# A change to a kernel

A Trainium2 kernel in Tile. Each change is traced through the code before it is run; then its result is given, and at the end why.

## The inputs

From the reference program:

~~~python
D_MODEL = 1024
BATCH = 1
SEQ = 512
DEPTH = 2
CHUNK = 64
Q_BLOCK = 128
EPS = 1e-6
ROPE_THETA = 10000.0
SB_HEAD_DIM = 64
SB_WIDTH = D_MODEL // 2
SB_HEADS = SB_WIDTH // SB_HEAD_DIM
DF_HEAD_DIM = 64
DF_WIDTH = D_MODEL - SB_WIDTH
DF_HEADS = DF_WIDTH // (2 * DF_HEAD_DIM)
MIX_WIDTH = SB_WIDTH + DF_WIDTH
PROJ_WIDTH = 3 * SB_WIDTH + 3 * DF_WIDTH
D_FF = 4 * D_MODEL
kernel_name = "hybrid_stickbreak_diffattn_sqrelu"
_drawn_inputs = setup_inputs
def setup_inputs(seed: int = 0) -> dict:
    key = jax.random.key(seed)
    ks = jax.random.split(key, 14)
    f32 = jnp.float32
    out_scale = (2.0 * DEPTH) ** -0.5
    x = jax.random.normal(ks[0], (BATCH, SEQ, D_MODEL), f32)
    w_in = jax.random.normal(ks[1], (DEPTH, D_MODEL, PROJ_WIDTH), f32) * D_MODEL ** -0.5
    w_o = jax.random.normal(ks[2], (DEPTH, MIX_WIDTH, D_MODEL), f32) * (MIX_WIDTH ** -0.5) * out_scale
    attn_norm = 1.0 + 0.02 * jax.random.normal(ks[3], (DEPTH, D_MODEL), f32)
    subln_norm = 1.0 + 0.02 * jax.random.normal(ks[4], (DEPTH, 2 * DF_HEAD_DIM), f32)
    lam_q1 = 0.1 * jax.random.normal(ks[5], (DEPTH, DF_HEAD_DIM), f32)
    lam_k1 = 0.1 * jax.random.normal(ks[6], (DEPTH, DF_HEAD_DIM), f32)
    lam_q2 = 0.1 * jax.random.normal(ks[7], (DEPTH, DF_HEAD_DIM), f32)
    lam_k2 = 0.1 * jax.random.normal(ks[8], (DEPTH, DF_HEAD_DIM), f32)
    mlp_norm = 1.0 + 0.02 * jax.random.normal(ks[9], (DEPTH, D_MODEL), f32)
    w_ff1 = jax.random.normal(ks[10], (DEPTH, D_MODEL, D_FF), f32) * D_MODEL ** -0.5
    w_ff2 = jax.random.normal(ks[11], (DEPTH, D_FF, D_MODEL), f32) * (D_FF ** -0.5) * out_scale
    final_norm = 1.0 + 0.02 * jax.random.normal(ks[12], (D_MODEL,), f32)
    return {"x": x, "w_in": w_in, "w_o": w_o, "attn_norm": attn_norm,
            "subln_norm": subln_norm, "lam_q1": lam_q1, "lam_k1": lam_k1,
            "lam_q2": lam_q2, "lam_k2": lam_k2, "mlp_norm": mlp_norm,
            "w_ff1": w_ff1, "w_ff2": w_ff2, "final_norm": final_norm}
def setup_inputs(seed=0):
    import zlib
    import numpy as np
    out = dict(_drawn_inputs(seed))
    spreads = {}
    factors = {'attn_norm': 4.3, 'subln_norm': 8.0, 'mlp_norm': 3.566, 'final_norm': 2.888}
    for name, (base, spread) in spreads.items():
        noise = np.random.default_rng([zlib.crc32(name.encode()), seed]).standard_normal(out[name].shape)
        drawn = base * np.exp(spread * noise) if base else spread * noise
        out[name] = __import__('jax').numpy.asarray(drawn.astype(out[name].dtype))
    for name, factor in factors.items():
        out[name] = (out[name] * factor).astype(out[name].dtype)
    return out
~~~

## The kernel

This version passes the check below. Parts that the changes do not touch are left out, as marked.

~~~python
import math
from contextlib import ExitStack
import concourse.bass as bass
import concourse.tile as tile
from concourse import mybir
from concourse.masks import make_identity
from concourse._compat import with_exitstack
F32 = mybir.dt.float32
F32R = mybir.dt.float32r
BF16 = mybir.dt.bfloat16
AF = mybir.ActivationFunctionType
ALU = mybir.AluOpType
AX = mybir.AxisListType
PSUM = bass.MemoryType.PSUM
P = 128
S = 512
D = 1024
L = 2
FF = 4096
KC = D // P
FC = FF // P
GROUPS = 4
GP = FC // GROUPS // 2
EPS = 1e-6
SCALE = 0.125
NEG = -1.0e30
MMC = 0.000422
ORDER = ("d0", "w0", "d1", "d2", "d3", "s0", "u0", "s1", "s2", "s3", "u2")
LAG2, LAG3, KSB = 2, 3, 8
MTB = 1
TB = 6
WARM = 8
RA, RB = (24, 26), (32, 31)
MAN = ()
APART = (("s", 0, 1), ("s", 3, 0), ("s", 3, 1))
_CTX = {}
DLY_R, DLY_D, DLY_S, DLY_Q = 3.5, 10.2, 9.0, 6.0
TAIL, ATT, DENSE, CAP = 6.0, 53.0, 145.0, 0.1
FORMS = ("11", "x3", "x2", "21", "x1", "x4", "22")
FORMS2 = ("11", "x3", "21", "x2", "x1", "x4", "22")
SIDE = {"11": 0, "x4": 1, "21": 2, "x1": 3, "x3": 4, "x2": 5, "22": 6}
HOME = {"11": 0, "x1": 0, "x3": 1, "x2": 1, "x4": 1, "22": 2, "21": 2}
CHAIN = {"11": "X", "x2": "X", "x1": "X", "22": "X", "x3": "V", "x4": "V", "21": "Y"}
SUMS = {"11": (1, 0), "x3": (0, 1), "x2": (0, 0), "21": (1, 0), "x1": (0, 1), "x4": (0, 0), "22": (1, 1)}
QUADS = ("11", "12", "22", "21")
SBQ, SBK, SBV, DFQ, DFK, DFV = (i * 512 for i in range(6))
def _unit_list():
    units = []
    def qk(l, cq, ck, b):
        units.append(("p", l, cq + b * P))
        units.append(("p", l, ck + b * P))
    for l in range(L):
        for item in ORDER:
            b = int(item[1])
            if item[0] == "d":
                units.append(("x", l, b, 0))
                units.append(("x", l, b, 1))
            elif item[0] == "s":
                qk(l, SBQ, SBK, b)
            elif item[0] == "w":
                units.extend(("w", l, part) for part in range(4))
            else:
                units.extend(("v", l, SBV + b * P, half) for half in range(2))
        for half in (1, 0):
            for j in range(4):
                units.append(("o", l, half, j))
        for g in range(GROUPS):
            if g == 0:
                units.extend(("1", l, f) for f in range(2 * GP))
            else:
                units.extend(("s", l, g, j, form) for j in range(2) for form in FORMS)
            for form in FORMS2:
                for c in range(GP // 2):
                    units.append(("f", l, g, form, c))
    return units
_UNITS = _unit_list()
_INDEX = {u: i for i, u in enumerate(_UNITS)}
_RING = [i for i, u in enumerate(_UNITS) if u[0] not in "fs"]
_SLOT = {u: n for n, u in enumerate(_RING)}
_QUAD = [(l, g, q, c) for l in range(L) for g in range(GROUPS) for c in range(GP // 2) for q in QUADS]
_FIRST = [(l, g, j, q) for l in range(L) for g in range(1, GROUPS) for j in range(2) for q in QUADS]
class _Weights:
    def __init__(self, nc, dram, rawp, splp):
        self.nc, self.dram, self.rawp = nc, dram, rawp
        self.loaded = self.split = self.used = self.turn = 0
        self.raw, self.tiles, self.home, self.then = {}, {}, {}, {}
        self.depth = 3
        self.limit = len(_RING) // L
        self.eager = False
        self.pools = [splp]
        self.owner = {}
        self.rest_of = {}
    def load(self, n):
        while self.loaded < min(n, self.limit):
            i = _RING[self.loaded]
            t = self.rawp.tile([P, 1024], F32, tag="raw", name=f"raw{i}")
            self.nc.sync.dma_start(t, self.dram[self.loaded])
            self.raw[i] = t
            self.loaded += 1
    def round(self, o, src):
        if self.eager:
            return self.nc.vector.tensor_copy(o, src)
        return self.nc.scalar.activation(o, src, AF.Copy)
    def split_part(self, i, a, b):
        nc = self.nc
        if i not in self.tiles and i in self.home:
            self.tiles[i] = self.home[i]
        if i not in self.tiles:
            k = self.spot(i)
            self.owner[k] = i
            self.turn = k + 1
            hi = self.pools[k // 2].tile([P, 1024], F32R, tag="whi", name=f"whi{i}")
            lo = self.pools[k // 2].tile([P, 1024], F32R, tag="wlo", name=f"wlo{i}")
            self.tiles[i] = (hi, lo)
        hi, lo = self.tiles[i]
        raw = self.first if (i, b) == (0, P) else self.raw[i]
        h = self.round(hi[:, a:b], raw[:, a:b])
        self.last = h, nc.vector.tensor_tensor(
            out=lo[:, a:b], in0=raw[:, a:b], in1=hi[:, a:b].bitcast(F32), op=ALU.subtract)
    def spot(self, i):
        n = 2 * len(self.pools) if _UNITS[i][0] in "1fs" else 2
        return self.turn % n if self.turn < n else 0
    def do_split(self, n, ahead=None):
        while self.split < min(n, len(_UNITS)):
            i = self.split
            kind = _UNITS[i][0]
            if ahead is not None and i > ahead and self.owner.get(self.spot(i), -1) >= ahead:
                break
            if kind not in "fs":
                self.load(_SLOT[i] + 1)
            self.split_part(i, 0, 1024)
            self.rest_of[i] = self.last[1]
            self.split += 1
            if kind not in "fs":
                self.load(_SLOT[i] + self.depth)
            for fn in self.then.pop(i, ()):
                fn()
    def next(self, kind, alone=False):
        i = self.used
        assert _UNITS[i][0] in kind
        self.used += 1
        if i > 0 and not alone:
            self.do_split(i + 2 * len(self.pools), i)
        return self.tiles.pop(i)
@with_exitstack
def trunk(ctx, tc, opened, xT, w, w2, w1, gfin, lamv, cos, sin, out):
    nc = tc.nc
    cp = ctx.enter_context(tc.tile_pool(name="cp", bufs=1))
    wraw = ctx.enter_context(tc.tile_pool(name="wraw", bufs=3))
    wspl = ctx.enter_context(tc.tile_pool(name="wspl", bufs=2))
    ps = ctx.enter_context(tc.tile_pool(name="ps", bufs=2, space=PSUM))
    dp = ctx.enter_context(tc.tile_pool(name="dp", bufs=1, space=bass.MemoryType.DRAM))
# ... lines 153 to 155 left out
    def bank(tag, name):
        if tag == "any":
            tag = ("mm", "s", "s", "mm", "s")[turn[0] % 5]
            turn[0] += 1
        ring[0] += tag == "s"
        return ps.tile([P, 512], F32, tag=tag, name=name, bufs=banks[tag])
    if MAN:
        ctx.enter_context(tc.manual_schedule(engines={getattr(mybir.EngineType, e) for e in MAN}))
    W = _Weights(nc, w, wraw, wspl)
    cp.tile([P, 32], F32, tag="lead", name="lead")
    begin = cp.tile([P, 192], F32, tag="begin", name="begin")
    g_all, W.first = begin[:, 0:64], begin[:, 64:192]
    x = cp.tile([P, KC, S], F32, tag="x", name="x")
    h_hi = cp.tile([P, KC, S], F32R, tag="h_hi", name="h_hi")
    h_lo = cp.tile([P, KC, S], F32R, tag="h_lo", name="h_lo")
    norms = cp.tile([P, 2, S], F32, tag="norms", name="norms")
    ssq, rbc = norms[:, 0, :], norms[:, 1, :]
    waves = cp.tile([P, 2, S], F32, tag="waves", name="waves")
    cos_t, sin_t = waves[:, 0, :], waves[:, 1, :]
    edge = cp.tile([P, S], F32, tag="edge", name="edge")
    ident = edge[:, 384:512]
    lam_sm = cp.tile([P, L, 2], F32, tag="lamsm", name="lam_sm")
    lam_ex = cp.tile([P, L, 2], F32, tag="lamex", name="lam_ex")
    raws = [wraw.tile([P, 1024], F32, tag="raw", name=f"raw{i}") for i in range(2)]
    nc.scalar.dma_start(begin, opened)
    nc.scalar.dma_start(raws[0][:, P : 4 * P], w[0][:, P : 4 * P])
    for c in range(KC):
        nc.sync.dma_start(x[:, c, :], xT[c])
        if c % 2 == 0:
            for i in range(c < 4, 2):
                nc.sync.dma_start(raws[i][:, c * P : (c + 2) * P], w[i][:, c * P : (c + 2) * P])
    W.raw = dict(enumerate(raws))
    W.loaded = 2
    W.load(3)
    make_identity(nc, ident)
    mhalf = cp.tile([P, 4], F32, tag="mhalf", name="mhalf")
    nc.vector.memset(mhalf, -0.5)
    nc.gpsimd.memset(edge[:, 0:384], 0.0)
    prime = cp.tile([P, 1], F32, tag="prime", name="prime")
    nc.scalar.activation(prime, mhalf[:, 0:1], AF.Exp)
    zeros = edge.bitcast(BF16)
    pw = bank("t", "warm")
    for _ in range(WARM):
        nc.tensor.matmul(pw, zeros[:, 0:128], zeros[:, 128:640], start=True, stop=True)
    def gcol(which, l, c):
        i = {"attn": l * 8, "mlp": 16 + l * 8, "final": 32, "sub": 40 + l}[which] + c
        return g_all[:, i : i + 1]
    nlam = cp.tile([P, L], F32, tag="nlam", name="nlam")
    gsub = cp.tile([P, L], F32, tag="gsub", name="gsub")
    rcol = cp.tile([P, 4], F32, tag="rcol", name="rcol")
    ms = cp.tile([P, 4], F32, tag="ms", name="ms")
    mean = cp.tile([P, 4], F32, tag="mean", name="mean")
    r2 = cp.tile([P, 4], F32, tag="r2", name="r2")
    fin = cp.tile([P, 24], F32, tag="fin", name="fin")
    cp.tile([P, 24], F32, tag="trail", name="trail")
    def split(hi, lo, src):
        a = nc.scalar.activation(hi, src, AF.Copy)
        nc.vector.tensor_tensor(out=lo, in0=src, in1=hi.bitcast(F32), op=ALU.subtract)
        return a
    def split_less(hi, lo, src):
        a = nc.scalar.activation(hi, src, AF.Copy, scale=-1.0)
        nc.vector.scalar_tensor_tensor(
            out=lo, in0=src, scalar=-1.0, in1=hi.bitcast(F32), op0=ALU.mult, op1=ALU.subtract)
        return a
    def make_h(c, g):
        a = nc.scalar.activation(h_hi[:, c, :], x[:, c, :], AF.Copy, scale=g)
        return a, nc.vector.scalar_tensor_tensor(
            out=h_lo[:, c, :], in0=x[:, c, :], scalar=g, in1=h_hi[:, c, :].bitcast(F32),
            op0=ALU.mult, op1=ALU.subtract)
    def add_sq(c, first, sqt, eng=nc.gpsimd):
        if first:
            return nc.scalar.activation(ssq, x[:, c, :], AF.Square), None
        sq = sqt("sq")
        s = nc.scalar.activation(sq, x[:, c, :], AF.Square)
        return s, eng.tensor_tensor(out=ssq, in0=ssq, in1=sq, op=ALU.add)
    def behind(a, b):
        tc.add_manual_dep(a.ins, b.ins.name, mybir.DependencyInfo(
            mybir.DependencyClass.NoSync, mybir.DependencyReason.DATA), reason="order")
    W.behind = behind
    def rms_a(src, inv_n, col, name, floor=None, last=None):
        pt = bank("t" if floor is None else "s", "rs_" + name)
        for j in range(4):
            turned = nc.tensor.transpose(pt[:, j * P : (j + 1) * P], src[:, j * P : (j + 1) * P], ident)
            if last is not None:
                behind(turned, last)
        nc.vector.tensor_reduce(out=ms, in_=pt.rearrange("p (j f) -> p j f", j=4), axis=AX.X, op=ALU.add)
        if floor is None:
            nc.vector.tensor_scalar(out=ms, in0=ms, scalar1=inv_n, scalar2=EPS, op0=ALU.mult, op1=ALU.add)
        else:
            nc.vector.scalar_tensor_tensor(
                out=ms, in0=ms, scalar=inv_n, in1=floor, op0=ALU.mult, op1=ALU.add)
        nc.gpsimd.tensor_tensor(out=col, in0=ms, in1=mhalf, op=ALU.pow)
    def rms_square(src, name):
        pt = bank("t", "rs_" + name)
        for j in range(4):
            nc.tensor.transpose(pt[:, j * P : (j + 1) * P], src[:, j * P : (j + 1) * P], ident)
        nc.vector.tensor_reduce(out=mean, in_=pt.rearrange("p (j f) -> p j f", j=4), axis=AX.X, op=ALU.add)
        nc.vector.tensor_scalar(out=mean, in0=mean, scalar1=1.0 / D, scalar2=EPS, op0=ALU.mult, op1=ALU.add)
        nc.vector.reciprocal(r2, mean)
    def rms_b(bc, name, col, tag="t"):
        pt = bank(tag, "rb_" + name)
        for j in range(4):
            nc.tensor.transpose(pt[:, j * P : (j + 1) * P], col[:, j : j + 1].to_broadcast([P, P]), ident)
        nc.scalar.copy(bc, pt)
    def three(pt, a, b, first, last, goes_on=False):
        ah, al = a
        bh, bl = b
        return (
            nc.tensor.matmul(pt, ah, bh, start=first, stop=False, skip_group_check=goes_on),
            nc.tensor.matmul(pt, ah, bl, start=False, stop=False, skip_group_check=goes_on),
            nc.tensor.matmul(pt, al, bh, start=False, stop=last, skip_group_check=goes_on))
    def hpair(c):
        return h_hi[:, c, :], h_lo[:, c, :]
    def wpair(u, c, n=P):
        return u[0][:, c * n : (c + 1) * n], u[1][:, c * n : (c + 1) * n]
    def block(name, tag="mm"):
        pt = bank(tag, name)
        u = W.next("px" if name[0] == "p" else "1")
        for c in range(KC):
            three(pt, wpair(u, c), hpair(c), c == 0, c == KC - 1)
            yield pt if c == KC - 1 else None
    def constants(a2):
        nc.sync.dma_start(cos_t, cos)
        nc.sync.dma_start(sin_t, sin)
        lam_in = a2.tile([P, L * 4 * 64], F32, tag="t", name="lam_in", bufs=TB)
        nc.sync.dma_start(lam_in, lamv.partition_broadcast(P))
        lam4 = lam_in.rearrange("p (l j d) -> p l j d", l=L, j=4)
        lam_pr = a2.tile([P, L, 2, 128], F32, tag="t", name="lam_pr", bufs=TB)[:, :, :, 0:64]
# ... lines 284 to 294 left out
    for l in range(L):
        with ExitStack() as actx:
            am = actx.enter_context(tc.tile_pool(name=f"am{l}", bufs=1))
            ap_ = actx.enter_context(tc.tile_pool(name=f"at{l}", bufs=1))
            a2 = actx.enter_context(tc.tile_pool(name=f"a2{l}", bufs=2))
            a3 = actx.enter_context(tc.tile_pool(name=f"a3{l}", bufs=2))
            md_hi = am.tile([P, 4, S], F32R, tag="mdh", name=f"mdh{l}")
            md_lo = ap_.tile([P, 4, S], F32R, tag="mdl", name=f"mdl{l}")
            vs = ap_.tile([P, 4, 8, P], F32R, tag="vs", name=f"vs{l}")
            vd_hi = ap_.tile([P, 4, 512], F32R, tag="vdh", name=f"vdh{l}")
            vd_lo = ap_.tile([P, 4, 512], F32R, tag="vdl", name=f"vdl{l}")
            ms_hi, ms_lo = vd_hi, vd_lo
            turned_ = ap_.tile([P, 2816], F32R, tag="turned", name=f"turned{l}")
# ... lines 308 to 311 left out
            def tt(name):
                return a2.tile([P, S], F32, tag="t", name=name, bufs=TB)
            def parts(name):
                return a2.tile([P, 2, 2, S], F32R, tag="hl", name=name)
# ... lines 316 to 368 left out
            def evict_v(pt, b, half):
                for n in range(2):
                    tb = 2 * half + n
                    src, r = pt[:, 256 * n : 256 * n + 256], rcol[:, tb : tb + 1]
                    hi, lo = (vs[:, tb, 2 * b : 2 * b + 4, a : a + 64] for a in (0, 64))
                    src = src.rearrange("p (h e) -> p h e", h=4)
                    nc.scalar.activation(hi, src, AF.Copy, scale=r)
                    nc.vector.scalar_tensor_tensor(
                        out=lo, in0=src, scalar=r, in1=hi.bitcast(F32), op0=ALU.mult, op1=ALU.subtract)
                if half == 1:
                    for i in (b, b + 1):
                        ready[("vs", i)] = clock[0] + 2.5
# ... lines 381 to 420 left out
            def defer(delay, fn):
                later.append((clock[0] + delay, fn))
                later.sort(key=lambda e: e[0])
            def stack_tiles(kind, b, which):
                nm = f"{l}{kind}{b}{which}"
                if which == "k":
                    pair = a2.tile([P, 2, 2, S], F32R, tag="stk", name="st" + nm)
                    out = [pair[:, 0], pair[:, 1], pair]
                else:
                    out = [a2.tile([P, 2, S], F32R, tag="stq", name="st" + nm)]
                stacks[(kind, b, which)] = out
                return out
            def move(dst, src):
                nc.sync.dma_start(dst.bitcast(F32), src.bitcast(F32))
# ... lines 435 to 443 left out
                def stack():
                    st = stack_tiles(kind, b, which)
                    for m in range(2):
                        r = slice(64 * m, 64 * m + 64)
                        if which == "q":
                            move(st[0][:, m, :], hl[r, :, :])
                        else:
                            for half in range(2):
                                move(st[half][:, m, :], hl[r, half, :].unsqueeze(1).to_broadcast([64, 2, S]))
# ... lines 453 to 483 left out
            def scores(pt, st, m, i):
                wp = P * (i + 1)
                q = st["q"][0]
                k, kl, pair = st["k"]
                qs = slice(i * P, (i + 1) * P)
                if i == 0:
                    both = pt[:, 0:256].rearrange("p (a k) -> p a k", a=2)
                    nc.tensor.matmul(both, q[:, m, qs], pair[:, :, m, 0:P], start=True, stop=True)
                    return
                nc.tensor.matmul(pt[:, 0:wp], q[:, m, qs], k[:, m, 0:wp], start=True, stop=False)
                nc.tensor.matmul(pt[:, 0:wp], q[:, m, qs], kl[:, m, 0:wp], start=False, stop=True)
            def s1_sb(u):
# ... lines 496 to 498 left out
                for i in (2 * half, 2 * half + 1):
# ... lines 500 to 503 left out
                    keep = a2.tile([P, S], F32, tag="ks", name="keep" + nm, bufs=KSB)
                    sig = a2.tile([P, S], F32, tag="ks", name="sig" + nm, bufs=KSB)
                    C = a3.tile([P, S + 1], F32, tag="C", name="C" + nm)
# ... lines 507 to 520 left out
            def s1_df(u):
# ... lines 522 to 524 left out
                if half == 0:
                    tops[b] = a3.tile([P, 4], F32, tag="top", name=f"top{l}{b}", bufs=3)
                top = tops[b]
                for i in (2 * half, 2 * half + 1):
                    wd = P * (i + 1)
                    nm = f"{l}d{b}{i}"
                    sm = a3.tile([P, 5], F32, tag="sm", name="sm" + nm, bufs=4)
# ... lines 532 to 534 left out
                    for m in range(2):
                        pt = bank("s", f"S{nm}{m}") if both is None else both[:, 256 * m : 256 * m + 256]
                        scores(pt, st, m, i)
                        p = a2.tile([P, S], F32, tag="ks", name=f"p{nm}{m}", bufs=KSB)
# ... lines 539 to 573 left out
            def table(fn, last):
                a = nc.scalar.activation(prime, mhalf[:, 0:1], fn)
                behind(a, last)
# ... lines 577 to 594 left out
            def s3(u, parts_):
# ... lines 596 to 626 left out
                if kind == "s":
                    if m == 0:
                        heads[("mt", b)] = a2.tile([P, S], F32, tag="mt", name=f"mt{l}{b}", bufs=MTB)
# ... lines 630 to 635 left out
                else:
                    os_ = a2.tile([P, S], F32, tag="mt", name=f"os{l}{b}", bufs=MTB)
# ... lines 638 to 640 left out
                    rc = a3.tile([P, 4], F32, tag="rc", name=f"rc{l}{b}")
# ... lines 642 to 653 left out
            def ok(key):
                return ready.get(key, 1e9) <= clock[0]
            late = []
            def start_norm():
                b, os_, sqo, rc = late[0]
                floor = a3.tile([P, 4], F32, tag="floor", name=f"floor{l}{b}")
                nc.vector.scalar_tensor_tensor(
                    out=floor, in0=tops[b], scalar=EPS, in1=tops[b], op0=ALU.mult, op1=ALU.mult)
                rms_a(sqo, 1.0 / P, rc, f"d{l}{b}", floor)
                return 0.43
            def finish():
                b, os_, _, rc = late.pop(0)
                rb = tt(f"rb{l}{b}")
                rms_b(rb, f"d{l}{b}", rc, "s")
                nc.gpsimd.tensor_mul(os_, os_, rb)
                split(md_hi[:, b, :], md_lo[:, b, :], os_)
                return 0.43
# ... lines 671 to 683 left out
            def values(u, parts_):
                while not ok(("v" + u["kind"], u["b"])):
                    yield 0
                yield from s3(u, parts_)
# ... lines 688 to 746 left out
                def walk(name, kind, b, which):
                    if kind in "wu":
                        for _ in all_values() if kind == "w" else values_of(b):
                            yield None
                    else:
                        yield from block(name, "mm")
# ... lines 753 to 790 left out
            clock[0] = 1e8
            for c in at:
                left += c
            print("attn", l, "dense", done, "spent", spent, "left", left)
# ... lines 795 to 798 left out
        with ExitStack() as fctx:
            fe = fctx.enter_context(tc.tile_pool(name=f"fe{l}", bufs=1))
            fp = fctx.enter_context(tc.tile_pool(name=f"ff{l}", bufs=1))
            f2 = fctx.enter_context(tc.tile_pool(name=f"f2{l}", bufs=2))
            last = l == L - 1
            y = {q: (fe if q == (0, 0) else fp).tile([P, 2, 512], F32, tag=f"y{q[0]}{q[1]}", name=f"y{q[0]}{q[1]}_{l}")
                 for q in ((0, 0), (1, 0), (0, 1), (1, 1))}
            def quad(g, q, c):
                return w2[((l * GROUPS + g) * GP // 2 + c) * len(QUADS) + QUADS.index(q)]
            kept = {(k, c): fp.tile([P, 1024], F32, tag=f"q{k}{c}", name=f"q{k}{c}_{l}")
                    for k in range(3) for c in range(GP // 2) if (k, c) != (2, 1)}
            kept[(2, 1)] = waves.rearrange("p a t -> p (a t)")
            sides = [[fp.tile([P, 7, 2, 256], F32R, tag=f"A{n}{j}", name=f"A{n}{j}_{l}") for n in "hl"] for j in range(2)]
            hx = [fp.tile([P, 3, 4, 256], F32R, tag=f"hx{n}", name=f"hx{n}_{l}") for n in "hl"]
            def fetch(g, form, c):
                t = W.raw[_INDEX[("f", l, g, form, c)]] = kept[(HOME[form], c)]
                nc.sync.dma_start(t, quad(g, "12" if form == "x3" else form, c))
                if form == "x3":
                    nc.gpsimd.dma_start(t, quad(g, "22", c), accum_op=ALU.add)
            def grow(g, form, q, c):
                t = W.raw[_INDEX[("f", l, g, form, c)]] = kept[(HOME[form], c)]
                if q == form:
                    nc.sync.dma_start(t, quad(g, q, c))
                else:
                    nc.gpsimd.dma_start(t, quad(g, q, c), accum_op=ALU.add)
            def on_chip(g, c):
                t = W.raw[_INDEX[("f", l, g, "x4", c)]] = kept[(1, c)]
                nc.vector.tensor_tensor(out=t, in0=t, in1=kept[(2, c)], op=ALU.add)
            def then(unit, fn, *args):
                W.then.setdefault(_INDEX[unit], []).append(lambda: fn(*args))
            groups = [(g, j) for g in range(1, GROUPS) for j in range(2)]
            spots = {"d": kept[(2, 1)], "e": norms.rearrange("p a t -> p (a t)")}
            serves = {"a": ("11", "x2"), "b": ("x1",), "c": ("22",), "d": ("21", "x4"), "e": ("x3",)}
            def bring(n, role):
                if n == len(groups):
                    return
                if role not in spots:
                    spots[role] = wraw.tile([P, 1024], F32, tag="raw", name=f"first_{role}{l}")
# ... lines 837 to 846 left out
            def add(to, by):
                nc.vector.tensor_tensor(out=spots[to], in0=spots[to], in1=spots[by], op=ALU.add)
            def skip():
                W.turn = (W.turn + 1) % 4
            def let_load():
                W.limit += len(_RING) // L if not last else 0
                W.load(W.loaded + W.depth)
# ... lines 854 to 888 left out
            if not last:
                park = dp.tile([KC, P, S], F32, tag="park", name="park")
                for c in range(KC):
                    nc.sync.dma_start(park[c], x[:, c, :])
            def tt2(out, a, b, op):
                return nc.vector.tensor_tensor(out=out, in0=a, in1=b, op=op)
            def evict_whole(pt, k):
                pair, which = k // 2, k % 2
                F = spots["de"[pair % 2]].rearrange("p (a t) -> p a t", a=4)
# ... lines 898 to 918 left out
            def scaled(out, c0, half, other, op):
                for c in range(4):
                    a = nc.vector.scalar_tensor_tensor(
                        out=out[:, c, :], in0=x[:, c0 + c, half], scalar=gcol("mlp", l, c0 + c), in1=other[:, c, :],
                        op0=ALU.mult, op1=op)
                    behind(a, ends["h"][1])
# ... lines 925 to 942 left out
            def temp(k, name):
                if k == 3:
                    return bank("o", name)
                while ring[0] % 3 != k:
                    bank("s", "skip")
                return bank("s", name)
            def chunk(j, k):
                return x[:, ((4, 5, 6, 7), (4, 5, 0, 1))[j][k], :]
            def quad_group(g, j, banks_):
                nm = f"{l}{g}{j}"
                X, V, Y = (temp(k, f"{n}{nm}") for k, n in zip(banks_, "XVY"))
                sx, v3 = x[:, 2, :], x[:, 3, :]
                F = [chunk(j, k) for k in range(4)]
                both = x[:, 4:8, :].rearrange("p (a b) t -> p a b t", b=2)[:, :, 0, :]
                if j:
                    both = x.rearrange("p (a b) t -> p a b t", b=4)[:, :, 0, :]
                hi, lo = ([e[:, k, :, :].rearrange("p a t -> p (a t)") for k in range(7)] for e in sides[j])
                for form in FORMS:
                    u = W.next("s")
                    to = {"x3": V, "x4": V, "21": Y}.get(form, X)
                    h = h_forms[form]
                    for pr in range(2):
                        for c in range(4):
                            at = 512 * pr + P * c
                            three(to[:, 256 * pr : 256 * pr + 256], (u[0][:, at : at + P], u[1][:, at : at + P]),
                                  (h[0][:, c, :], h[1][:, c, :]),
                                  form in ("11", "x3") and pr == c == 0, pr == 1 and c == 3, True)
                    if form == "11":
                        nc.scalar.copy(Y, X)
                    elif form == "x3":
                        nc.scalar.copy(v3, V)
                    elif form == "x2":
                        nc.scalar.copy(sx, X)
                    elif form == "21":
                        nc.scalar.activation(F[1], Y, AF.Relu)
                        nc.scalar.activation(F[1], F[1], AF.Square)
                        split(hi[0], lo[0], F[1])
                    elif form == "x1":
                        nc.vector.scalar_tensor_tensor(
                            out=F[2], in0=X, scalar=-1.0, in1=v3, op0=ALU.mult, op1=ALU.subtract)
                    elif form == "x4":
                        tt2(F[0], V, sx, ALU.add)
                        nc.scalar.activation(both, both, AF.Relu)
                        nc.scalar.activation(both, both, AF.Square)
                        split(hi[1], lo[1], F[2])
                        tt2(F[1], F[1], F[0], ALU.subtract)
                        tt2(F[0], F[2], F[0], ALU.subtract)
                        tt2(F[2], F[2], F[1], ALU.add)
                        split(sides[j][0][:, 3:5, :, :].rearrange("p k a t -> p (k a t)"),
                              sides[j][1][:, 3:5, :, :].rearrange("p k a t -> p (k a t)"),
                              x[:, 4:6, :].rearrange("p c t -> p (c t)"))
                    else:
                        nc.scalar.activation(F[3], X, AF.Relu, scale=-1.0)
                        nc.scalar.activation(F[3], F[3], AF.Square)
                    if j and form in ("11", "x3", "x2"):
                        rest_of_forms(0, {"11": "21", "x3": "x2", "x2": "22"}[form])
            def rest_of_forms(j, form):
                F = [chunk(j, k) for k in range(4)]
                hi, lo = ([e[:, k, :, :].rearrange("p a t -> p (a t)") for k in range(7)] for e in sides[j])
                if form == "21":
                    split(hi[2], lo[2], F[3])
                elif form == "x2":
                    split_less(hi[5], lo[5], F[2])
                elif form == "22":
                    tt2(F[3], F[2], F[3], ALU.subtract)
                    split(hi[6], lo[6], F[3])
            fresh = set() if last else set(y)
            def place(tb, j):
                return y[(tb // 2, j)][:, tb % 2, :]
            def gather(quad, banks_, rs=(0, 1)):
                steps = []
                for r in rs:
                    tb = 2 * quad[0] + r
                    o, by = place(tb, quad[1]), r2[:, tb : tb + 1]
                    if quad in fresh:
                        steps.append(nc.scalar.activation(o, banks_[r], AF.Copy, scale=by))
# ... lines 1019 to 1024 left out
            def forth(tb, j):
                pt = bank("t", f"xT{tb}{j}")
                for k in range(4):
                    nc.tensor.transpose(pt[:, k * P : (k + 1) * P], x[:, 4 * j + k, tb * P : (tb + 1) * P], ident)
                nc.scalar.activation(place(tb, j), pt, AF.Copy, scale=-1.0 if j else 1.0)
            columns, rests = {}, []
            def back(c):
                pt = bank("t", f"yT{l}{c}")
                for tb in range(4):
                    nc.tensor.transpose(pt[:, tb * P : (tb + 1) * P], place(tb, c // 4)[:, c % 4 * P : (c % 4 + 1) * P], ident)
                columns[c] = nc.vector.tensor_tensor(
                    out=x[:, c, :], in0=x[:, c, :], in1=pt, op=ALU.add if c < 4 else ALU.subtract)
                return make_h(c, gcol("attn", l + 1, c))
            def square(tb, j):
                return nc.scalar.activation(
                    ft(f"junk{tb}{j}"), place(tb, j), AF.Square, accum_out=fin[:, 4 * tb + 4 + j : 4 * tb + 5 + j])
            def add_half(bank_):
                o = place(3, 1)[:, 0:256]
                return nc.vector.scalar_tensor_tensor(
                    out=o, in0=bank_[:, 0:256], scalar=r2[:, 3:4], in1=o, op0=ALU.mult, op1=ALU.add)
            def last_row(bank_):
                half = [place(3, 1)[:, 0:256], bank_[:, 0:256]]
                m = [fin[:, n : n + 1] for n in (16, 17, 18, 19, 0)]
                by = r2[:, 3:4]
                ends = [nc.scalar.activation(
                    ft(f"junk3{n}")[:, 0:256], half[n], AF.Square, scale=by if n else 1.0,
                    accum_out=m[4] if n else m[1]) for n in range(2)]
                part = nc.vector.tensor_scalar(
                    out=m[2], in0=m[0], scalar1=m[1], scalar2=D * EPS, op0=ALU.add, op1=ALU.add)
                whole = nc.vector.tensor_tensor(out=m[4], in0=m[4], in1=m[2], op=ALU.add)
                nc.gpsimd.tensor_tensor(out=m[3], in0=m[4], in1=mhalf[:, 0:1], op=ALU.pow)
                return ends, part, whole
            def store_last(bank_):
                o = place(3, 1)
                done = store(3, 0, True)
                for n in range(2):
                    cols = slice(256 * n, 256 * n + 256)
                    nc.vector.scalar_tensor_tensor(
                        out=o[:, cols], in0=bank_[:, 0:256] if n else o[:, cols],
                        scalar=fin[:, 19:20], in1=x[:, 0, 0:256] if n else gf[1][:, cols], op0=ALU.mult, op1=ALU.mult)
                    nc.sync.dma_start(out[3, :, 512 + 256 * n : 768 + 256 * n], o[:, cols])
                return done
            def root(tb):
                m = [fin[:, 4 * tb + 4 + n : 4 * tb + 5 + n] for n in range(4)]
                s = nc.vector.tensor_scalar(
                    out=m[2], in0=m[0], scalar1=m[1], scalar2=D * EPS, op0=ALU.add, op1=ALU.add)
                nc.gpsimd.tensor_tensor(out=m[3], in0=m[2], in1=mhalf[:, 0:1], op=ALU.pow)
                return s
            def weigh(tb, j):
                o = place(tb, j)
                return nc.vector.tensor_mul(o, o, gf[j])
            def store(tb, j, weighed):
                o = place(tb, j)
                r = fin[:, 4 * tb + 7 : 4 * tb + 8]
                if weighed:
                    done = nc.scalar.activation(o, o, AF.Copy, scale=r)
                else:
                    done = nc.vector.scalar_tensor_tensor(
                        out=o, in0=o, scalar=r, in1=gf[j], op0=ALU.mult, op1=ALU.mult)
                (nc.scalar if (tb, j) == (3, 0) else nc.sync).dma_start(out[tb, :, 512 * j : 512 * j + 512], o)
                return done
            def in_order(*steps):
                for p, q in zip(steps[1:], steps):
                    behind(p, q)
            gf = [x[:, 2, :], x[:, 3, :]]
            def ft(name):
                n = turn[0] = turn[0] + 1
                return x[:, 4 + n % 4, :]
            for g in range(GROUPS):
# ... lines 1094 to 1117 left out
                for form in FORMS2:
# ... lines 1119 to 1125 left out
                    if tail and last:
                        turned = gather(total, to)
                        to = [temp(k, f"Z{l}{k}") for k in (r_, s_)]
                        opens = True
                        work = [(c, i, r, n) for r, n in ((0, 0), (1, 1), (1, 2)) for c in range(GP // 2) for i in range(2)]
                        halves = [to[1], bank("mm", "half")]
                        nc.tensor.matmul(
                            halves[1][:, 0:256], zeros[:, 0:128], zeros[:, 128:384], start=True, stop=False)
                        seed = nc.scalar.activation(
                            halves[1][:, 0:256], place(3, 1)[:, 256:512], AF.Copy, scale=mean[:, 3:4])
                    elif end and last and form == "x4":
                        work.sort(key=lambda e: e[2])
                    held = {}
                    for n, (c, i, r, part) in enumerate(work):
                        if c not in held:
                            held[c] = W.next("f")
                        u = held[c]
                        hi, lo = (e[:, :, i, :] for e in sides[c])
                        rs = slice(r * P, r * P + P)
                        mine = [m for m, e in enumerate(work) if e[2:] == (r, part)]
                        pt, b_ = to[r], wpair(u, i, 512)
                        if part:
                            pt = halves[part - 1][:, 0:256]
                            b_ = [e[:, 256 * part - 256 : 256 * part] for e in b_]
                        three(pt, (hi[:, SIDE[form], rs], lo[:, SIDE[form], rs]), b_,
                              opens and n == mine[0] and part < 2, n == mine[-1], not opens)
                        if tail and last and n == 3:
                            squares += [square(0, 0), seed, square(1, 0)]
                            first += [weighed[2], turned[1], came[1], root(0), weighed[3], root(1), store(0, 0, False)]
                            squares.append(store(0, 1, True))
                            first += [*gather(total, to, (0,)), store(1, 0, False)]
                            squares += [square(2, 1), store(1, 1, True)]
                        if end and not last and form == "22" and n % 2:
                            h = back(n // 2)
                            rests.append(h[1])
                            halfway = h
                    if tail:
                        break
                    if end or form not in ("x3", "21"):
                        came = gather(total, to)
                    if g and form in ("11", "x3"):
                        rest_of_forms(1, "x2" if form == "11" else "22")
                    if end and not last and form in ("21", "x2"):
                        for c in range(4 * (form == "x2"), 4 * (form == "x2") + 4):
                            nc.sync.dma_start(x[:, c, :], park[c])
                    if end and last and form == "x3":
                        for c in range(2):
                            nc.sync.dma_start(gf[c], gfin[512 * c : 512 * c + 512].partition_broadcast(P))
# ... lines 1174 to 1209 left out
        kind, l = u[0], u[1]
# ... lines 1211 to 1258 left out
def kernel(**inputs):
# ... lines 1260 to 1267 left out
    for name, a in laid.items():
        arrays[f"in_{name}"] = a
        args.append(nc.dram_tensor(f"in_{name}", a.shape, _mybir.dt.from_np(a.dtype), kind="ExternalInput").ap())
    args.append(nc.dram_tensor("out_xT", (4, P, D), F32, kind="ExternalOutput").ap())
# ... lines 1272 to 1276 left out
~~~

## The check

Each version is built for the chip and then run in the instruction-level simulator with its race detector on. The run must end, and the outputs must be finite and agree with the reference within bounds. A version can fail by a data race, a semaphore race, a deadlock, NaN or inf, wrong values, a read of memory that it has not written, or a refusal by the build. The simulator fills memory that was never written with NaN and refuses most reads of bytes that still belong to an earlier tile. Tile gives a tile its slot at its first write; tiles of one tag take their slots in the order in which the code first writes them, while other ready work may be reordered; a deadlock over slots is found when the kernel is built.

## Change 1, to the kernel above

~~~diff
--- before.py
+++ after.py
@@ -34,6 +34,13 @@
 MAN = ()
 APART = (("s", 0, 1), ("s", 3, 0), ("s", 3, 1))
 _CTX = {}
+ASIDE, PAD = 16, 64
+BACK, SWAP, HALF, FINE = "back", "swap", "half", "fine"
+FIRST_TURNS = [(BACK, a, b) for a in (0, 16, 32, 48) for b in (0, 16, 32, 48)]
+FIRST_TURNS += [(BACK, a, b) for a, b in (
+    (8, 8), (8, 24), (24, 8), (24, 24), (40, 40), (56, 56), (0, 8), (8, 16), (16, 8), (0, 24), (24, 16))]
+FIRST_TURNS += [(w, a, b) for w in (SWAP, HALF, FINE) for a, b in ((0, 0), (0, 16), (16, 16), (16, 32), (16, 0))]
+SECOND_TURNS = ((None, 0, 0), (None, 16, 16), (None, 0, 16), (BACK, 0, 0), (BACK, 16, 16), (HALF, 0, 0), (SWAP, 0, 0), (None, 32, 32))
 DLY_R, DLY_D, DLY_S, DLY_Q = 3.5, 10.2, 9.0, 6.0
 TAIL, ATT, DENSE, CAP = 6.0, 53.0, 145.0, 0.1
 FORMS = ("11", "x3", "x2", "21", "x1", "x4", "22")
@@ -74,6 +81,12 @@
                     units.append(("f", l, g, form, c))
     return units
 _UNITS = _unit_list()
+def _turn_of(u):
+    l, g = u[1], u[2]
+    if u[0] == "s":
+        n = ((l * 3 + g - 1) * 2 + u[3]) * 7 + FORMS.index(u[4])
+        return FIRST_TURNS[n // 2]
+    return SECOND_TURNS[l * GROUPS + g]
 _INDEX = {u: i for i, u in enumerate(_UNITS)}
 _RING = [i for i, u in enumerate(_UNITS) if u[0] not in "fs"]
 _SLOT = {u: n for n, u in enumerate(_RING)}
@@ -109,8 +122,11 @@
             k = self.spot(i)
             self.owner[k] = i
             self.turn = k + 1
-            hi = self.pools[k // 2].tile([P, 1024], F32R, tag="whi", name=f"whi{i}")
-            lo = self.pools[k // 2].tile([P, 1024], F32R, tag="wlo", name=f"wlo{i}")
+            kind = _UNITS[i][0]
+            a, b_ = _turn_of(_UNITS[i])[1:] if kind in "fs" else (0, ASIDE) if kind == "v" else (0, 0)
+            two = self.pools[k // 2].tile([P, 2048 + PAD], F32R, tag="wtwo", name=f"wtwo{i}")
+            low, high = two[:, min(a, b_) :][:, 0:1024], two[:, 1024 + max(a, b_) :][:, 0:1024]
+            hi, lo = (low, high) if a <= b_ else (high, low)
             self.tiles[i] = (hi, lo)
         hi, lo = self.tiles[i]
         raw = self.first if (i, b) == (0, P) else self.raw[i]
@@ -257,9 +273,20 @@
         for j in range(4):
             nc.tensor.transpose(pt[:, j * P : (j + 1) * P], col[:, j : j + 1].to_broadcast([P, P]), ident)
         nc.scalar.copy(bc, pt)
-    def three(pt, a, b, first, last, goes_on=False):
+    def walked(t, way):
+        n = t.shape[-1]
+        if way == BACK:
+            return t.rearrange("p (a b) -> p a b", b=32)[:, ::-1, :]
+        if way == SWAP:
+            return t.rearrange("p (a b c) -> p a b c", b=2, c=32)[:, :, ::-1, :]
+        if way == HALF:
+            return t.rearrange("p (a b c) -> p a b c", b=4, c=32)[:, :, ::-1, :]
+        return t.rearrange("p (a b c) -> p a b c", b=2, c=16)[:, :, ::-1, :]
+    def three(pt, a, b, first, last, goes_on=False, way=None):
         ah, al = a
         bh, bl = b
+        if way:
+            pt, bh, bl = (walked(e, way) for e in (pt, bh, bl))
         return (
             nc.tensor.matmul(pt, ah, bh, start=first, stop=False, skip_group_check=goes_on),
             nc.tensor.matmul(pt, ah, bl, start=False, stop=False, skip_group_check=goes_on),
@@ -808,7 +835,12 @@
             kept = {(k, c): fp.tile([P, 1024], F32, tag=f"q{k}{c}", name=f"q{k}{c}_{l}")
                     for k in range(3) for c in range(GP // 2) if (k, c) != (2, 1)}
             kept[(2, 1)] = waves.rearrange("p a t -> p (a t)")
-            sides = [[fp.tile([P, 7, 2, 256], F32R, tag=f"A{n}{j}", name=f"A{n}{j}_{l}") for n in "hl"] for j in range(2)]
+            sides = []
+            for j in range(2):
+                hi = fp.tile([P, 7, 2, 256], F32R, tag=f"Ah{j}", name=f"Ah{j}_{l}")
+                lo = fp.tile([P, 3648], F32R, tag=f"Al{j}", name=f"Al{j}_{l}")[:, 0 : 7 * 520]
+                lo = lo.rearrange("p (k b) -> p k b", k=7)[:, :, 0:512].rearrange("p k (a t) -> p k a t", a=2)
+                sides.append([hi, lo])
             hx = [fp.tile([P, 3, 4, 256], F32R, tag=f"hx{n}", name=f"hx{n}_{l}") for n in "hl"]
             def fetch(g, form, c):
                 t = W.raw[_INDEX[("f", l, g, form, c)]] = kept[(HOME[form], c)]
@@ -966,7 +998,8 @@
                             at = 512 * pr + P * c
                             three(to[:, 256 * pr : 256 * pr + 256], (u[0][:, at : at + P], u[1][:, at : at + P]),
                                   (h[0][:, c, :], h[1][:, c, :]),
-                                  form in ("11", "x3") and pr == c == 0, pr == 1 and c == 3, True)
+                                  form in ("11", "x3") and pr == c == 0, pr == 1 and c == 3, True,
+                                  _turn_of(("s", l, g, j, form))[0])
                     if form == "11":
                         nc.scalar.copy(Y, X)
                     elif form == "x3":
@@ -988,9 +1021,9 @@
                         tt2(F[1], F[1], F[0], ALU.subtract)
                         tt2(F[0], F[2], F[0], ALU.subtract)
                         tt2(F[2], F[2], F[1], ALU.add)
-                        split(sides[j][0][:, 3:5, :, :].rearrange("p k a t -> p (k a t)"),
-                              sides[j][1][:, 3:5, :, :].rearrange("p k a t -> p (k a t)"),
-                              x[:, 4:6, :].rearrange("p c t -> p (c t)"))
+                        split(sides[j][0][:, 3:5, :, :].rearrange("p k a t -> p k (a t)"),
+                              sides[j][1][:, 3:5, :, :].rearrange("p k a t -> p k (a t)"),
+                              x[:, 4:6, :])
                     else:
                         nc.scalar.activation(F[3], X, AF.Relu, scale=-1.0)
                         nc.scalar.activation(F[3], F[3], AF.Square)
@@ -1148,7 +1181,8 @@
                             pt = halves[part - 1][:, 0:256]
                             b_ = [e[:, 256 * part - 256 : 256 * part] for e in b_]
                         three(pt, (hi[:, SIDE[form], rs], lo[:, SIDE[form], rs]), b_,
-                              opens and n == mine[0] and part < 2, n == mine[-1], not opens)
+                              opens and n == mine[0] and part < 2, n == mine[-1], not opens,
+                              None if part else _turn_of(("f", l, g, form, c))[0])
                         if tail and last and n == 3:
                             squares += [square(0, 0), seed, square(1, 0)]
                             first += [weighed[2], turned[1], came[1], root(0), weighed[3], root(1), store(0, 0, False)]
~~~

### Trace

1. The diff, hunk by hunk.
- H1: constants ASIDE 16, PAD 64, the tables FIRST_TURNS and SECOND_TURNS.
- H2: `_turn_of(u)` indexes those tables.
- H3: `split_part` replaces tags whi and wlo by one tile `wtwo` [P, 2112] F32R, with hi and lo as offset views. Pools: `self.pools`.
- H4: `walked` reverses blocks of columns; `three` applies it to `pt`, `bh`, `bl`.
- H5: the `Al{j}` tiles in `fp` become [P, 3648], viewed with a row step of 520.
- H6: `quad_group` passes a way for "s" units into PSUM banks X, V, Y.
- H7: the x4 `split` uses [P, 2, 512] operands.
- H8: the "f" units pass a way unless `part`.

2. H1 and H2. Does an index run off a table? FIRST_TURNS holds 16 + 11 + 15 = 42 entries. First "s" unit: l=0, g=1, j=0, form "11", n=0, entry (BACK, 0, 0). Middle: l=1, g=1, j=0, form "11", n = (3·2)·7 = 42, entry 21, (BACK, 56, 56). Last: l=1, g=3, j=1, form "22", n = (5·2+1)·7+6 = 83, entry 41, (FINE, 16, 0). SECOND_TURNS has 8 entries and l·4+g reaches 7. `FORMS` and `GROUPS` are looked up at call time. Both ranges fit.

3. H3, bounds and overlap. `low` covers [min, min+1024) and `high` covers [1024+max, 2048+max). Since min ≤ max the two never overlap. The largest offset is 56, so the end is 2104 ≤ 2112. For (16, 0): a > b_, hi = [1040, 2064), lo = [0, 1024). For kind "v": hi = [0, 1024), lo = [1040, 2064). Offsets count 4-byte elements; the Trainium skill, "SBUF — State Buffer", asks only that an operand start at a multiple of its element size. `self.round(hi[:, a:b], ...)` and the subtract into `lo[:, a:b]` write every column that `wpair` and `u[0][:, at : at + P]` later read. The pad columns are neither written nor read through these views. The new name `b_` leaves the argument `b` intact for `(i, b) == (0, P)`.

4. H3, slots. Does one tag in place of two create a deadlock? Before, unit i took one whi slot and one wlo slot out of 2 each in `wspl`. Now it takes one wtwo slot out of 2. First write is still the hi rounding. The slot is free when all readers of both halves of the unit two turns back have finished. In `three` the last reader of ah is matmul 2 and of al matmul 3 of the same call, so the rounding waits for one more matmul that depends on nothing later. In the moving role (`bh` in matmuls 1 and 3) hi was already the last read. No new cycle follows from the printed lines. `all_values` and `values_of`, which read the "w" and "v" units, are left out.

5. H3 and H5, space, bytes per partition. A wtwo slot is 2112·4 = 8448 against 2·4096 = 8192, so +256 per slot. `wspl` grows 512. `spot` and `skip` count four spots, so a second pool of two slots in the FF phase adds 512 more; the line that appends it is left out. `Al{j}` is 3648·4 = 14592 against 3584·4 = 14336, +256 each, 512. Growth: 512 in attention, 1536 in FF.
Printed FF total: cp holds x, h_hi, h_lo 49152, norms and waves 8192, edge 2048, begin 768, and twelve small tiles, about 400 unpadded. wraw 12288. wspl 16896. y 4·4096 = 16384. kept 5·4096 = 20480. sides 2·(14336+14592) = 57856. hx 2·12288 = 24576. Sum 209040, before the second weight pool of 16896. With it the sum is 225936, above the ≈208 KiB (212992) usable and under the 224 KiB (229376) active. The same sum for the passing code is 224400, so either the limit here is larger than 212992 or tiles share bytes in unprinted lines. The total cannot be formed; against 229376 about 3.4 KB remain before padding. This place stays open as a possible build refusal.

6. H4 and H6, values. Matmul column t of the output comes from column t of the moving operand. `walked` applies the same permutation to `pt`, `bh` and `bl`, and all have the same last size. In `quad_group` `to[:, 256*pr : 256*pr+256]` and `h[0][:, c, :]` are 256 wide. BACK: a=8 blocks of 32, stream order 224..255, 192..223, down to 0..31. SWAP: a=4, b=2, c=32. HALF: a=2, b=4, c=32. FINE: a=8, b=2, c=16. Each divides 256. In H8 the width is 512 from `wpair(u, i, 512)`: BACK a=16, HALF a=4, SWAP a=8. Each output column is named once and receives the product of its own input column, so the sums equal the old ones.

7. H4, accumulation bits. Does a reversed start address alter what `start=True` clears? The Trainium skill, "PSUM — Partial Sum Buffer", states that a first matmul clears the bits of the whole 2 KiB bank holding the output's start address, and that a strided output sets bits only on the columns addressed. Form "11", pr=0, c=0, BACK: start column 224, byte 896, inside bank X; columns 0..255 are set. pr=1, c=0 has start False, finds bits clear on 256..511 and overwrites. Later forms "x2", "x1", "22" add onto X, on the same columns. For 512-wide BACK the start is column 480, byte 1920 < 2048. Y is written by `nc.scalar.copy(Y, X)` and then accumulated by "21" without start; the set of columns and the bank sequence from `temp` are untouched by the diff, so the bit state met is the one met before.

8. H4, legality. The walked operands are the moving operand in SBUF and the PSUM output. Dim 0 remains the partition. There are at most three free dims, the innermost with step 1 and runs of 32 or 16 fp32, so pairs stay inside 8-byte cachelines. Steps are −32, −16 and +32 to +128, far inside 16 bits. The passing `scores` already gives a 3-D F32R moving operand, which covers the rank of BACK for that operand but not the sign. On a negative step in a matmul's moving operand or PSUM output the Trainium skill does not say; backward steps are given there for VectorE operands and for the weight column step. This is the second open place. The footprint of each view is the same column range as before, so the readers `nc.scalar.copy(sx, X)` and `gather` depend on the same bank.

9. H5 and H7. 7·520 = 3640 ≤ 3648. Row k covers [520k, 520k+512); row 6 ends at 3632. `e[:, k, :, :].rearrange("p a t -> p (a t)")` merges a (step 256) with t (256), still contiguous. The old "(k a t)" merge would fail at step 520; H7 keeps k apart, with hi, lo and `x[:, 4:6, :]` all [P, 2, 512], rows 3 and 4 from chunks 4 and 5 as before. The reader `e[:, :, i, :]` then `lo[:, SIDE[form], rs]` lands at 520·SIDE + 256i + 128r, within written columns. `evict_whole`, which fills the sides for g=0, is partly left out; no hunk touches it.

10. H8. With `part` set the way is None, so `halves` and the seeded half keep their plain order. For l=0, g=0..2 the way is None and only offsets move.

11. Weighing. No fault is certain. Indices, bounds, values, written bits and slots close in steps 2 to 4, 6, 7 and 9. Two build refusals remain possible: SBUF space after 1536 more bytes, and the reversed matmul patterns. The riskiest new access is the reversed PSUM output; its values are closed by `pt, bh, bl = (walked(e, way) for e in (pt, bh, bl))`. The forecast is a pass, with a refusal by the build as the likeliest failure.

Verdict before the run: it passes the check (chance of passing: 66 in 100).

### Result

The version read memory that it had not written, or went out of bounds.

~~~text
RuntimeError: Attempt to read data for sbuf tensor wtwo62_3486 (id: 392) accessed memory that's potentially conflicting with
  - wtwo54_3281 (line 127, id: 384)
~~~

## Trying a fix

The message says that a read of `wtwo62` met bytes still owned by `wtwo54`. Unit 62 is the "s" unit l=0, g=1, j=1, "x3": n=8, entry 4, (BACK, 16, 0). The line `a, b_ = _turn_of(...)` of change 1 rebinds `split_part`'s argument `a` from 0 to 16, so `hi[:, a:b]` and `lo[:, a:b]` omit columns 0 to 15. `hi` starts at tile column 1040, leaving 1040..1055 unwritten. Unit 54 wrote 1024..2047; units 58 and 59, layout (0, 32), write from 1056, so whichever likely came between leaves 54's bytes there for the matmul's `ah`. Step 3 guarded `b` but missed `a`. The offsets need names of their own, which also mends every shifted "f" unit; widening the later writes would leave the argument clobbered.

~~~diff
--- before.py
+++ after.py
@@ -124,8 +124,8 @@
             self.turn = k + 1
             kind = _UNITS[i][0]
-            a, b_ = _turn_of(_UNITS[i])[1:] if kind in "fs" else (0, ASIDE) if kind == "v" else (0, 0)
+            hi_at, lo_at = _turn_of(_UNITS[i])[1:] if kind in "fs" else (0, ASIDE) if kind == "v" else (0, 0)
             two = self.pools[k // 2].tile([P, 2048 + PAD], F32R, tag="wtwo", name=f"wtwo{i}")
-            low, high = two[:, min(a, b_) :][:, 0:1024], two[:, 1024 + max(a, b_) :][:, 0:1024]
-            hi, lo = (low, high) if a <= b_ else (high, low)
+            low, high = two[:, min(hi_at, lo_at) :][:, 0:1024], two[:, 1024 + max(hi_at, lo_at) :][:, 0:1024]
+            hi, lo = (low, high) if hi_at <= lo_at else (high, low)
             self.tiles[i] = (hi, lo)
         hi, lo = self.tiles[i]
~~~

With `a` left at 0, the full split writes columns 0 to 1023 of both views, so every later read finds bytes of its own tile. No space, slot or instruction count changes. The run reached the simulator, so the build accepted the space and the reversed patterns. The remaining risk is a fault later in the run, in the SWAP, HALF or FINE walks or the layer 1 "f" units, which this stop hid; their column arithmetic closes, so a pass is likely. Chance of passing: 90 in 100.

The patched version passed the check.

The run confirms the cause: with the offsets named `hi_at` and `lo_at` the check passes. The patch cures the fault and gives up nothing: the single `wtwo` tile, all offsets and the `walked` patterns stay. That unit 58 or 59 held the slot between was a guess at left-out lines, and the message does not confirm it. The patched version was not run on a chip. No other printed place needs the mend.

## Why change 1 failed

The deciding rule is that of the code: `split_part(self, i, a, b)` uses `a` as the first column to fill, so it must still hold the caller's value at the writes. `do_split` passes (0, 1024). In the original kernel no line of `split_part` assigned `a`, and both halves were filled whole.

By the code, a chip would in unit 62 multiply by 16 stale columns of hi and 16 of lo, and give wrong values (not run).

The trace in hindsight. Step 3 went wrong by omission: "The new name `b_` leaves the argument `b` intact" is true, but `a` is an argument too. The step worked the case (16, 0) without carrying a=16 into `hi[:, a:b]`.

Its claim that the two writes cover "every column" read later is false whenever `a` ≠ 0. Step 10's "only offsets move" is false for g=1, (None, 16, 16), and step 11's "No fault is certain" and its claim that the values close fall with these. Step 6's "so the sums equal the old ones" also fails wherever `a` ≠ 0: the permutation is sound, but the first `a` columns of the weights are stale.

Step 5 miscounts: there are thirteen small tiles, 452 bytes unpadded, not twelve and about 400.

The two open places, space and reversed patterns, brought no refusal, and the patched version passes with both unchanged. Reversed patterns were not run on a chip.

To carry over. When a change adds assignments inside a function, compare every assigned name with the parameters and other names whose old value a later line still reads. Then carry the first nonzero table value into the slices that follow, to see which columns are really written.
